# A change to a kernel

A Trainium2 kernel in raw Bass. Each change is traced through the code before it is run; then its result is given, and at the end why.

## The inputs

From the reference program:

~~~python
D_MODEL = 1024
BATCH = 1
SEQ = 256
DEPTH = 1
POOL_WIDTH = D_MODEL // 2
POOL_WINDOWS = (2, 4, 8, 16)
N_POOL_GROUPS = 4
POOL_GROUP = POOL_WIDTH // N_POOL_GROUPS
HEAD_DIM = 64
N_Q_HEADS = (D_MODEL // 2) // HEAD_DIM
N_KV_HEADS = N_Q_HEADS // 4
Q_PER_KV = N_Q_HEADS // N_KV_HEADS
ATTN_WIDTH = N_Q_HEADS * HEAD_DIM
KV_WIDTH = N_KV_HEADS * HEAD_DIM
WINDOW = 128
BLOCK = 128
N_BUCKETS = 32
MAX_DISTANCE = 128
N_EXPERTS = 32
TOP_K = 4
D_FF = D_MODEL
SWIGLU_LIMIT = 7.0
SWIGLU_ALPHA = 1.702
RMS_EPS = 1e-5
IN_WIDTH = POOL_WIDTH + ATTN_WIDTH + 2 * KV_WIDTH + 2 * D_MODEL
SPLITS = (POOL_WIDTH,
          POOL_WIDTH + ATTN_WIDTH,
          POOL_WIDTH + ATTN_WIDTH + KV_WIDTH,
          POOL_WIDTH + ATTN_WIDTH + 2 * KV_WIDTH,
          POOL_WIDTH + ATTN_WIDTH + 2 * KV_WIDTH + D_MODEL)
kernel_name = "hybrid_pool_swa_sink_moe"
_drawn_inputs = setup_inputs
def setup_inputs(seed: int = 0) -> dict:
    key = jax.random.key(seed)
    ks = jax.random.split(key, 20)
    f32 = jnp.float32
    n = lambda k, shape, s: jax.random.normal(k, shape, f32) * s
    return {
        "x": n(ks[0], (BATCH, SEQ, D_MODEL), 1.0),
        "norm1_g": 1.0 + n(ks[1], (DEPTH, D_MODEL), 0.02),
        "w_in": n(ks[2], (DEPTH, D_MODEL, IN_WIDTH), D_MODEL ** -0.5),
        "pool_w": n(ks[3], (DEPTH, N_POOL_GROUPS, POOL_GROUP, POOL_GROUP), POOL_GROUP ** -0.5),
        "pool_scale": 1.0 + n(ks[4], (DEPTH, POOL_WIDTH), 0.02),
        "w_pool_proj": n(ks[5], (DEPTH, POOL_WIDTH, D_MODEL), POOL_WIDTH ** -0.5),
        "sinks": n(ks[6], (DEPTH, N_Q_HEADS), 1.0),
        "w_attn_proj": n(ks[7], (DEPTH, ATTN_WIDTH, D_MODEL), ATTN_WIDTH ** -0.5),
        "w_out": n(ks[8], (DEPTH, D_MODEL, D_MODEL), D_MODEL ** -0.5),
        "norm2_g": 1.0 + n(ks[9], (DEPTH, D_MODEL), 0.02),
        "w_router": n(ks[10], (DEPTH, D_MODEL, N_EXPERTS), D_MODEL ** -0.5),
        "b_router": n(ks[11], (DEPTH, N_EXPERTS), 0.01),
        "w_up": n(ks[12], (DEPTH, N_EXPERTS, D_MODEL, 2 * D_FF), D_MODEL ** -0.5),
        "b_up": n(ks[13], (DEPTH, N_EXPERTS, 2 * D_FF), 0.01),
        "w_down": n(ks[14], (DEPTH, N_EXPERTS, D_FF, D_MODEL), D_FF ** -0.5),
        "b_down": n(ks[15], (DEPTH, N_EXPERTS, D_MODEL), 0.01),
        "rel_bias": n(ks[16], (N_BUCKETS, N_Q_HEADS), 0.5),
        "final_g": 1.0 + n(ks[17], (D_MODEL,), 0.02),
    }
def setup_inputs(seed=0):
    import zlib
    import numpy as np
    out = dict(_drawn_inputs(seed))
    spreads = {}
    factors = {'sinks': 2.829, 'b_up': 8.0, 'b_down': 8.0, 'final_g': 2.871}
    for name, (base, spread) in spreads.items():
        noise = np.random.default_rng([zlib.crc32(name.encode()), seed]).standard_normal(out[name].shape)
        drawn = base * np.exp(spread * noise) if base else spread * noise
        out[name] = __import__('jax').numpy.asarray(drawn.astype(out[name].dtype))
    for name, factor in factors.items():
        out[name] = (out[name] * factor).astype(out[name].dtype)
    return out
~~~

## The kernel

This version passes the check below. Parts that the changes do not touch are left out, as marked.

~~~python
import math
from contextlib import ExitStack
import numpy as np
import concourse.bass as bass
from concourse import mybir
F32 = mybir.dt.float32
I32 = mybir.dt.int32
ALU = mybir.AluOpType
ACT = mybir.ActivationFunctionType
AX = mybir.AxisListType
P = 128
D = 1024
SEQ = 256
TT = SEQ // P
KD = D // P
POOL_WIDTH = 512
POOL_WINDOWS = (2, 4, 8, 16)
NG = len(POOL_WINDOWS)
PAD = max(POOL_WINDOWS)
HEADS, KV_HEADS, HD = 8, 2, 64
ATTN_WIDTH = HEADS * HD
KW = ATTN_WIDTH // P
WINDOW = 128
N_BUCKETS, MAX_DISTANCE = 32, 128
MASKED = -1e30
E, TOP_K = 32, 4
LIMIT, ALPHA, EPS = 7.0, 1.702, 1e-5
SLOTS = P // 2
PASSES = E // 2
ROUNDS = SEQ // SLOTS - 1
LISTED = 16
NJ, CH = 4, 512
CF = CH // 2
UNRANKED = 1024.0
NEVER = -3.0e38
R = 10
SLOT = KD * CH
LANDED = 16
BIAS_PASS = 2
C_U, C_KV, C_Q, C_GP, W_POOL, C_GPA, W_ATTN, C_GA, C_GA2, W_OUT0, W_OUT1 = range(11)
# ... lines 41 to 44 left out
KK, MH = 4, 2
UP_LOADS = 2 * KK
LOADS = UP_LOADS + 2 * MH
EXPERTS_AT = MIXER_LOADS
ALL_LOADS = EXPERTS_AT + PASSES * LOADS - 1
FIRST, LAST = 0, PASSES - 1
# ... lines 51 to 71 left out
def count_landed():
    loads = [len(range(slot, MIXER_LOADS, R)) for slot in range(R)]
    at = {}
    for g, i in ORDER:
        slot = (EXPERTS_AT + position(g, i)) % R
# ... lines 77 to 80 left out
        else:
            loads[slot] += 1
            at[g, i] = slot, loads[slot]
    return at, loads
# ... lines 85 to 91 stand in the diff
         + [("pool0", "act"), ("pool1", "act")]
         + [(f"scores1_{i}", "dve") for i in range(4)] + [(f"scores0_{i}", "dve") for i in range(2)]
         + [(f"gate{j}{half}", "dve") for j in range(LAST_POOL) for half in "ab"]
         + [(f"probsT{i}", "act" if i % 2 else "dve") for i in range(6)]
         + [(f"gate{LAST_POOL}{half}", "dve") for half in "ab"] + [("attn0", "dve"), ("attn1", "dve")]
         + [(f"gate{j}{half}", "dve") for j in range(LAST_POOL + 1, PAIRS) for half in "ab"]
# ... lines 98 to 100 left out
UNIT = {name: n for n, (name, _) in enumerate(UNITS)}
# ... lines 102 to 108 left out
def bucket_map():
    dist = 2 * WINDOW - 1 - np.arange(3 * WINDOW)
    inside = (dist >= 0) & (dist < WINDOW)
    rows = np.zeros((N_BUCKETS + 1, 3 * WINDOW), np.float32)
    rows[t5_bucket(np.clip(dist, 0, None))[inside], np.flatnonzero(inside)] = 1.0
    rows[N_BUCKETS, ~inside] = MASKED
    return rows
def hybrid_block_kernel(nc, x, norm1_g, w_in, pool_w, pool_scale, w_pool_proj, sinks, w_attn_proj,
# ... lines 117 to 122 left out
    with ExitStack() as ctx:
        def sb(name, shape, dt=F32):
            return ctx.enter_context(nc.sbuf_tensor(name, shape, dt))
        def sem(name):
            return ctx.enter_context(nc.semaphore(name))
        ring = sb("ring", [P, R, SLOT])
# ... lines 129 to 131 left out
        hT = h_buf[:, :].rearrange("p (k t) -> p k t", k=KD)
# ... lines 133 to 139 left out
        mixedT = m_buf[:, :].rearrange("p (k t) -> p k t", k=KD)
# ... lines 141 to 143 left out
        pooledT = u_buf[:, 0:NG * SEQ].rearrange("p (g t) -> p g t", g=NG)
# ... lines 145 to 150 left out
        z_buf = sb("z_buf", [P, D])
        zT = z_buf[:, :].rearrange("p (g t) -> p g t", g=NG)
        attnT = z_buf[:, :].rearrange("p (k t) -> p k t", k=KW)
# ... lines 154 to 169 left out
        ones, before = row_buf[:, 0:P], row_buf[:, P:2 * P]
        rows = row_buf[:, 0:P].rearrange("p (e s) -> p e s", e=2)
# ... lines 172 to 190 left out
        gate = sb("gate", [P, TT, E])
# ... lines 192 to 201 left out
        parts = y[:, 0:SEQ]
        g1_rows = y[0:KD, CH:CH + P]
        scores1 = ring[:, 7, 0:2048].rearrange("p (h k) -> p h k", h=HEADS)
        scores0 = ring[:, 7, 2048:3072].rearrange("p (h k) -> p h k", h=HEADS)
        band = ring[:, 8, 0:2048].rearrange("p (h k) -> p h k", h=HEADS)
        xT = ring[:, 8, 2048:4096].rearrange("p (k t) -> p k t", k=KD)
        qT = ring[:, 7, 3072:4096].rearrange("p (k t) -> p k t", k=KW)
        kT = ring[:, 9, 3072:3584].rearrange("p (k t) -> p k t", k=KV_HEADS)
        vv = ring[:, 9, 3584:3840].rearrange("p (t d) -> p t d", t=TT)
        probsT1 = ring[:, 9, 0:2048].rearrange("p (h k q) -> p h k q", h=HEADS, k=2)
        probsT0 = ring[:, 9, 2048:3072].rearrange("p (h q) -> p h q", h=HEADS)
# ... lines 213 to 218 stand in the diff
        fin_g = ring[:, fin_slot, 0:D]
        full = [sem(f"slot{i}_full") for i in range(R)]
        x_loaded = [sem("x0_loaded"), sem("x1_loaded")]
        g2_loaded, g1_turned, g1_ready, w_u_begun = sem("g2_loaded"), sem("g1_turned"), sem("g1_ready"), sem("w_u_begun")
# ... lines 223 to 235 left out
        unit_done = sem("unit_done")
        emptied = {"dve": sem("emptied_by_dve"), "act": sem("emptied_by_act")}
# ... lines 238 to 243 left out
        xT_moved, w_out0_done, first_done = sem("xT_moved"), sem("w_out0_done"), sem("first_done")
        w_rt_ready, deal_ready = sem("w_rt_ready"), sem("deal_ready")
        x1T_ready, x1sq_ready, x1sq_added = sem("x1T_ready"), sem("x1sq_ready"), sem("x1sq_added")
        summed = sem("summed")
# ... lines 248 to 253 stand in the diff
        chosen_ready, gates_ready = sem("chosen_ready"), sem("gates_ready")
        extra_ready = sem("extra_ready")
        up_done, cols_done = sem("up_done"), sem("cols_done")
        glu_ready, lin_ready = sem("glu_ready"), sem("lin_ready")
# ... lines 258 to 278 left out
        def emptied_at(name):
            if name == "rstd_rows":
                return hT_ready, KD
            if name.startswith("outT"):
                return x1T_ready, int(name[4:]) + 5
            if name == "squares":
                return std_ready, 2 * TT
            n = UNIT[name]
            by = UNITS[n][1]
            return emptied[by], sum(b == by for _, b in UNITS[:n + 1])
        def load_at(n):
            return full[n % R], LANDED * (n // R + 1)
# ... lines 291 to 296 left out
        def gate_weights(j):
            at = (GATE_POOL_AT if j <= LAST_POOL else GATE_ATTN_AT) + 2 * (j % (LAST_POOL + 1)) * P
            n = W_IN_LOAD[at // CH]
            wide = CH if n != C_GA2 else CH // 2
# ... lines 301 to 306 stand in the diff
        block = ctx.enter_context(nc.Block())
        @block.sync
        def _(sp):
            def load_w_in(n, c):
                wide = min(CH, w_in_d.shape[1] - c * CH)
                sp.dma_start(ring[:, n % R, 0:KD * wide].rearrange("p (k n) -> p k n", k=KD),
                             w_in_d[:, c * CH:c * CH + wide].rearrange("(k p) n -> p k n", p=P)).then_inc(full[n % R], LANDED)
            def load_rows(n, src):
                sp.dma_start(ring[:, n % R, :].rearrange("p (k n) -> p k n", n=D),
                             src.rearrange("(k p) n -> p k n", p=P)).then_inc(full[n % R], LANDED)
            def load_expert(slot, load, pair):
                dst = ring[:, slot, :]
                if load < UP_LOADS:
                    kk, e = load // 2, load % 2
                    src = w_up_d[bass.ds(pair * 2 + e, 1)].rearrange("e (p k) n -> p (e k n)", p=P)
                    sp.dma_start(dst, src[:, kk * SLOT:(kk + 1) * SLOT]).then_inc(full[slot], LANDED)
                else:
                    m, e = (load - UP_LOADS) // 2, load % 2
                    src = w_down_d[bass.ds(pair * 2 + e, 1), m * CH:(m + 1) * CH, :].rearrange("e (p k) n -> p (e k n)", p=P)
                    sp.dma_start(dst, src).then_inc(full[slot], LANDED)
            def load_two(g, i):
# ... lines 328 to 333 left out
                sp.dma_start(ring[:, slot:slot + 2, :].rearrange("p s n -> p (s n)"), src).then_inc(full[slot], LANDED)
            def load_half(slot, g, load, h, landed):
                part = slice(h * SLOT // 2, (h + 1) * SLOT // 2)
# ... lines 337 to 343 left out
                sp.dma_start(ring[:, slot, part], src[:, part]).then_inc(landed, 16)
            def load_tail():
                src = w_down_d[2 * LAST:2 * LAST + 2, CH:2 * CH, :].rearrange("e (p k) n -> p e k n", p=P)
                pieces = [(slice(0, 2), slice(0, D)), (slice(2, 3), slice(0, D)), (slice(3, 4), slice(0, CH)), (slice(3, 4), slice(CH, D))]
                for (ks, cols), landed in zip(pieces, tail_landed):
                    for e in range(2):
                        dst = ring[:, slot_of(LAST, LOADS - 2 + e), :].rearrange("p (k n) -> p k n", n=D)
                        sp.dma_start(dst[:, ks, cols], src[:, e, ks, cols]).then_inc(landed, 16)
# ... lines 352 to 354 left out
            for h, landed in enumerate((w_u_begun, full[C_U])):
                sp.dma_start(ring[:, C_U, h * SLOT // 2:(h + 1) * SLOT // 2].rearrange("p (k n) -> p k n", n=CH), w_u[h]).then_inc(landed, 16)
# ... lines 357 to 361 left out
            sp.wait_ge(unit_done, UNIT["pool1"] + 1)
            for j in range(NJ):
                sp.dma_start(bup[j * E:(j + 1) * E, :], b_up[0][:, j * CH:(j + 1) * CH]).then_inc(bup_loaded, 16)
# ... lines 365 to 371 left out
            sp.wait_ge(unit_done, UNIT["attn1"] + 1)
# ... lines 373 to 387 left out
            for load in (2, 3, 0, 4, 6, 5, 1, 8, 9, 10):
                slot = slot_of(FIRST, load)
                sp.wait_ge(unit_done, UNIT[last_use[slot]] + 1)
# ... lines 391 to 401 left out
            for g in range(LAST - 1):
# ... lines 403 to 413 left out
                if g == FIRST:
# ... lines 415 to 428 left out
                    rows = ((g + 1, 6, (down_done, 1), up3_landed), (g + 1, UP_LOADS, (down_done, MH), down0_landed),
# ... lines 430 to 465 left out
            for t in range(TT):
                sp.wait_ge(result1_ready, t + 1)
                sp.dma_start(out_d[t][:, CH:D], result[:, t, CH:D]).then_inc(stored, 16)
            sp.wait_ge(stored, 16 * 4)
        @block.gpsimd
        def _(pool):
# ... lines 472 to 486 left out
            pool.wait_ge(*emptied_at("bias_rows"))
# ... lines 488 to 492 left out
            for step in range(NG):
                if step == 0:
                    pool.wait_ge(*emptied_at("u1"))
                else:
                    pool.wait_ge(summed, step)
                dst, far = sums[step % 2], 1 << step
                nc.gpsimd.tensor_tensor(dst[:, step:NG, PAD:], src[:, step:NG, PAD:],
                                        src[:, step:NG, PAD - far:PAD + SEQ - far], ALU.add).then_inc(summed, 1)
# ... lines 501 to 524 stand in the diff
                pool.wait_ge(cols_done, NJ)
                nc.gpsimd.tensor_scalar(acc[:, t, :].rearrange("p (q k) -> p k q", k=KD), x1r[:, t, :].rearrange("p (k q) -> p k q", k=KD),
                                        std[:, t:t + 1], None, ALU.mult).then_inc(x1_ready, 1)
            pool.wait_ge(extra_ready, 1)
            extras = pool.value_load(n_extra[0:1, 0:1], min_val=0, max_val=LISTED)
            pool.wait_ge(fin_loaded, 16)
            def scale_by_g(t):
                pool.wait_ge(added, (extras + PASSES - 1) * 4 + (t - 3))
                nc.gpsimd.tensor_tensor(result[:, t, 0:CH], acc[:, t, 0:CH], fin_g[:, 0:CH], ALU.mult).then_inc(scaled_ready, 1)
            scale_by_g(0)
            pool.wait_ge(ss_ready, TT)
            nc.gpsimd.tensor_scalar(late_bias, ss_half[:, :, 0], 1.0 / D, EPS, ALU.mult, ALU.add).then_inc(late_ready, 1)
# ... lines 537 to 539 left out
            nc.gpsimd.tensor_scalar(result[:, 0, 0:CH], result[:, 0, 0:CH], rstd[:, 0:1], None, ALU.mult).then_inc(first0_ready, 1)
        @block.scalar
        def _(act):
# ... lines 543 to 552 left out
            for t in range(TT):
                act.wait_ge(x_loaded[t], 16)
                link(nc.scalar.activation(squares[:, t, :], acc[:, t, :], ACT.Square, accum_out=ss[:, t:t + 1]))
                nc.scalar.activation(std[:, t:t + 1], ss[:, t:t + 1], ACT.Sqrt, bias=eps,
                                     scale=1.0 / D).then_inc(std_ready, 1)
            for m in range(4):
                act.wait_ge(unit_done, UNIT[f"xT{m}"] + 1)
                nc.scalar.copy(xT[:, 2 * m:2 * m + 2, :].rearrange("p k t -> p (k t)"), bank[UNIT[f"xT{m}"] % 8][:, :]).then_inc(emptied["act"], 1)
# ... lines 561 to 567 left out
            for i in range(2):
                act.wait_ge(unit_done, UNIT[f"q{i}"] + 1)
                nc.scalar.mul(qT[:, 2 * i:2 * i + 2, :].rearrange("p k (b q) -> p (k b) q", q=P),
                              bank[UNIT[f"q{i}"] % 8][:, :].rearrange("p (b q) -> p b q", q=P)[:, :, ::-1],
                              HD ** -0.5).then_inc(emptied["act"], 1)
            act.wait_ge(psc_loaded, 16)
            for i in range(2):
                act.wait_ge(unit_done, UNIT[f"pool{i}"] + 1)
# ... lines 576 to 578 left out
                ins.then_inc(emptied["act"], 1)
# ... lines 580 to 585 left out
            def gate_sigmoid(j):
                act.wait_ge(pre_ready, j + 1)
                nc.scalar.activation(pre[j % 2], pre[j % 2], ACT.Sigmoid).then_inc(sig_ready, 1)
            for j in range(LAST_POOL):
                gate_sigmoid(j)
            for i in range(1, 6, 2):
                u = UNIT[f"probsT{i}"]
                act.wait_ge(unit_done, u + 1)
                dst = probsT1[:, 2 * i:2 * i + 2] if i < 4 else probsT0[:, 4 * (i - 4):4 * (i - 4) + 4]
                dst = dst.rearrange("p h k q -> p (h k q)") if i < 4 else dst.rearrange("p h q -> p (h q)")
                nc.scalar.copy(dst, bank[u % 8][:, :]).then_inc(emptied["act"], 1)
            for j in range(LAST_POOL, PAIRS):
                gate_sigmoid(j)
            act.wait_ge(unit_done, UNIT[f"gate{PAIRS - 1}b"] + 1)
# ... lines 600 to 611 left out
            for j in range(4):
                t, half = j % 2, j // 2
# ... lines 614 to 674 left out
            for t, ready in enumerate((first0_ready, result0_ready)):
                act.wait_ge(ready, 1)
                act.dma_start(out_d[t][:, 0:CH], result[:, t, 0:CH]).then_inc(stored, 16)
        @block.tensor
        def _(pe):
            def begin(name):
                n = UNIT[name]
                if n >= 8:
                    pe.wait_ge(*emptied_at(UNITS[n - 8][0]))
# ... lines 684 to 690 left out
            nc.tensor.matmul(bank[UNIT["u0"]][:, 0:KD], g1_rows, ident[0:KD, 0:KD], start=True, stop=True).then_inc(g1_turned, 1)
            keep_warm(bank[UNIT["u1"]], 4)
            bs = [begin(f"xT{m}") for m in range(4)]
            for t in range(TT):
                pe.wait_ge(x_loaded[t], 16)
                for k in range(KD):
                    ins = nc.tensor.transpose(bs[k // 2][:, (k % 2) * SEQ + t * P:(k % 2) * SEQ + (t + 1) * P],
                                              acc[:, t, k * P:(k + 1) * P], ident[:, :])
                    if t == TT - 1 and k % 2 == 1:
                        ins.then_inc(unit_done, 1)
# ... lines 701 to 705 left out
            ins.then_inc(unit_done, 1)
            pe.wait_ge(bias_in_loaded, 32)
            b = begin("bias_rows")
            nc.tensor.matmul(b[0:HEADS, 0:3 * WINDOW], rel, bmap, start=True, stop=True).then_inc(unit_done, 1)
# ... lines 710 to 717 left out
            for k in range(KD):
                if k == 0:
                    pe.wait_ge(w_u_begun, 16)
                if k == KD // 2:
                    pe.wait_ge(*load_at(C_U))
                pe.wait_ge(hT_ready, k + 1)
                for c in range(4):
                    ins = nc.tensor.matmul(us[c // 2][:, (c % 2) * SEQ:(c % 2 + 1) * SEQ], chunk(C_U)[:, k, c * P:(c + 1) * P], hT[:, k, :],
                                           start=(k == 0 and c % 2 == 0), stop=(k == KD - 1), skip_group_check=True)
                    if k == KD - 1 and c % 2 == 1:
                        ins.then_inc(unit_done, 1)
            pe.wait_ge(*load_at(C_KV))
# ... lines 730 to 735 left out
            ins.then_inc(unit_done, 1)
            pe.wait_ge(*load_at(C_Q))
            for i in range(2):
# ... lines 739 to 741 left out
                ins.then_inc(unit_done, 1)
            pe.wait_ge(pw_loaded, 16)
            pe.wait_ge(z_ready, 1)
            for i in range(2):
                b = begin(f"pool{i}")
                for g in (2 * i, 2 * i + 1):
                    ins = nc.tensor.matmul(b[:, (g % 2) * SEQ:(g % 2 + 1) * SEQ], pwt[:, g, :], zT[:, g, :], start=True, stop=True)
                ins.then_inc(unit_done, 1)
            pe.wait_ge(*emptied_at("q1"))
            pe.wait_ge(*emptied_at("kv"))
            for blk, keys, groups in ((1, 2 * WINDOW, ((0, 1, 2, 3), (4, 5, 6, 7))), (0, WINDOW, (tuple(range(8)),))):
                for n, hs in enumerate(groups):
                    bs = [begin(f"scores{blk}_{2 * n + odd}") for odd in range(2)]
                    for at, h in enumerate(hs):
                        lo = HD * (h % 2)
                        ins = nc.tensor.matmul(bs[h % 2][:, (at // 2) * keys:(at // 2 + 1) * keys],
                                               qT[lo:lo + HD, h // 2, blk * P:(blk + 1) * P],
                                               kT[lo:lo + HD, h // 4, 0:keys], start=True, stop=True)
# ... lines 760 to 804 stand in the diff
                b = begin(f"probsT{i}")
                if i == 0:
                    pe.wait_ge(probs_ready, 1)
                for n in range(4):
# ... lines 809 to 813 left out
                ins.then_inc(unit_done, 1)
            gate_pair(LAST_POOL)
            for i in range(2):
                b = begin(f"attn{i}")
                if i == 0:
                    pe.wait_ge(*emptied_at("probsT4"))
                    pe.wait_ge(*emptied_at("probsT5"))
                for hp in (2 * i, 2 * i + 1):
                    at = (hp % 2) * SEQ
# ... lines 823 to 829 left out
                ins.then_inc(unit_done, 1)
# ... lines 831 to 837 left out
            pe.wait_ge(*load_at(W_OUT0))
            for k in range(4):
                pe.wait_ge(mixed_ready, k + 1)
# ... lines 841 to 867 left out
            def turn_back(j, ks):
                t, half = j % 2, j // 2
# ... lines 870 to 873 left out
            pe.wait_ge(*load_at(W_OUT1))
            pe.wait_ge(mixed_ready, KD)
            for c in range(KD):
# ... lines 877 to 880 left out
                ins.then_inc((first_done, unit_done)[c // 4], 1)
# ... lines 882 to 933 left out
            def turn_hid(g, m, pairs, apart=False):
# ... lines 935 to 937 left out
                for c in range(4):
                    part = hid[:, 4 * m + c::KD] if pairs else hid[:, m * CH + c:(m + 1) * CH:4]
# ... lines 940 to 1154 left out
            with pe.If(extras > 0):
                with pe.Fori(0, extras) as t:
                    def slot_load(load):
                        slot = extra_slots[load]
                        landed = LANDED_LOADS[slot]
                        pe.wait_ge(full[slot], t * (LANDED * extra_slots.count(slot))
# ... lines 1161 to 1170 left out
        def _(dve):
# ... lines 1172 to 1176 left out
            def unit(name):
                dve.wait_ge(unit_done, UNIT[name] + 1)
                return bank[UNIT[name] % 8]
            def empties(ins):
                ins.then_inc(emptied["dve"], 1)
            def invert_std(t, first):
                dve.wait_ge(std_ready, first + t + 1)
                nc.vector.reciprocal(rstd[:, t:t + 1], std[:, t:t + 1]).then_inc(rstd_ready, 1)
            dve.wait_ge(g1_turned, 1)
            nc.vector.tensor_copy(g1, bank[UNIT["u0"]][:, 0:KD]).then_inc(g1_ready, 1)
            dve.wait_ge(consts, 4)
            for t in range(TT):
                invert_std(t, 0)
                dve.wait_ge(rstd_ready, t + 1)
                nc.vector.tensor_scalar(diag[:, t, :], ident[:, :], rstd[:, t:t + 1], None, ALU.mult).then_inc(diag_ready, 1)
            dve.wait_ge(g1_ready, 1)
            b = unit("rstd_rows")
            for k in range(KD):
                dve.wait_ge(*emptied_at(f"xT{k // 2}"))
# ... lines 1196 to 1209 left out
            for i in range(2):
                b = unit(f"u{i}")
                empties(nc.vector.tensor_copy(uT[:, 2 * i:2 * i + 2, PAD:], b[:, :].rearrange("p (g t) -> p g t", g=2)))
            h_low, h_high = hT[:, 0:KD // 2, :], hT[:, KD // 2:KD, :]
            t1, t2, t3, t4 = (hT_sums[:, i] for i in range(4))
            nc.vector.tensor_tensor(t1, h_low[:, :, P:SEQ], h_low[:, :, 0:P], ALU.subtract).then_inc(hT_sums_ready, 1)
            nc.vector.tensor_tensor(t3, h_high[:, :, P:SEQ], h_low[:, :, P:SEQ], ALU.subtract).then_inc(hT_sums_ready, 1)
            dve.wait_ge(hT_sums_ready, 1)
            nc.vector.tensor_tensor(t2, h_high[:, :, P:SEQ], t1, ALU.subtract).then_inc(hT_sums_ready, 1)
            dve.wait_ge(hT_sums_ready, 3)
            nc.vector.tensor_tensor(t4, t2, h_high[:, :, 0:P], ALU.subtract).then_inc(hT_sums_ready, 1)
            b = unit("kv")
            for kv in range(KV_HEADS):
                for half in range(2):
                    nc.vector.tensor_copy(kT[half * HD:(half + 1) * HD, kv, :], b[kv * HD:(kv + 1) * HD, 0:SEQ])
            empties(nc.vector.tensor_copy(vv.rearrange("p t d -> p (t d)"), b[:, SEQ:2 * SEQ]))
            dve.wait_ge(summed, NG)
            dve.wait_ge(*emptied_at("u1"))
            for g, w in enumerate(POOL_WINDOWS):
                nc.vector.scalar_tensor_tensor(zT[:, g, :], sums[g % 2][:, g, PAD:], 1.0 / w, uT[:, g, PAD:], ALU.mult, ALU.subtract)
# ... lines 1230 to 1235 stand in the diff
                h0 = 4 * (n // 2) + n % 2
                empties(nc.vector.tensor_tensor(scores1[:, h0:h0 + 3:2, :], b[:, :].rearrange("p (h k) -> p h k", h=2),
                                                band[:, h0:h0 + 3:2, :], ALU.add))
            for n in range(2):
                b = unit(f"scores0_{n}")
                empties(nc.vector.tensor_tensor(scores0[:, n:HEADS:2, :], b[:, :].rearrange("p (h k) -> p h k", h=4),
# ... lines 1242 to 1298 stand in the diff
            nc.vector.tensor_tensor(scores0, scores0, stat[:, 4, 0, :].unsqueeze(2).broadcast_to([P, HEADS, WINDOW]), ALU.mult)
            read_second(1)
            nc.vector.tensor_tensor(scores1, scores1, stat[:, 4, 1, :].unsqueeze(2).broadcast_to([P, HEADS, 2 * WINDOW]),
                                    ALU.mult).then_inc(probs_ready, 1)
# ... lines 1303 to 1331 stand in the diff
            dve.wait_ge(router_loaded, 32)
            dve.wait_ge(g2_loaded, 16)
            nc.vector.tensor_tensor(w_rt, w_rt, g2.unsqueeze(2).broadcast_to([P, KD, E]), ALU.mult).then_inc(w_rt_ready, 1)
            nc.vector.tensor_copy(deal.rearrange("p (k q) -> p k q", k=KD), ident[:, :].rearrange("p (q k) -> p k q", k=KD)).then_inc(deal_ready, 1)
            dve.wait_ge(xT_moved, 2)
            for c in range(KD):
                b = bank[UNIT[f"outT{c % 4}"] % 8]
                if c < 4:
                    dve.wait_ge(first_done, c + 1)
                else:
                    dve.wait_ge(unit_done, UNIT[f"outT{c - 4}"] + 1)
                nc.vector.tensor_tensor(x1T[:, c, :], x1T[:, c, :], b[:, (c // 4) * SEQ:(c // 4 + 1) * SEQ], ALU.add).then_inc(x1T_ready, 1)
                if 1 <= c < KD - 1:
# ... lines 1345 to 1347 left out
                    nc.vector.tensor_tensor(sq_sum, sq_sum, x1sq[c % 2], ALU.add).then_inc(x1sq_added, 1)
                if c == 6:
                    dve.wait_ge(parts_done, 1)
                    nc.vector.tensor_copy(parts, bank[UNIT["logits"] % 8][:, 0:SEQ]).then_inc(parts_copied, 1)
# ... lines 1352 to 1359 left out
            dve.wait_ge(*emptied_at("logits"))
# ... lines 1361 to 1367 left out
            nc.vector.tensor_tensor(dist_max, logits, top[:, :, 0:1].broadcast_to([P, TT, E]), ALU.subtract).then_inc(centred, 1)
# ... lines 1369 to 1372 left out
            dve.wait_ge(*emptied_at("ranks"))
# ... lines 1374 to 1380 left out
            def build_spread(g, pair):
                two = bass.ds(pair * 2, 2)
                dve.wait_ge(pick_ready, g + 1)
                nc.vector.tensor_tensor(spread4, pick4, gate[:, :, two].unsqueeze(3).broadcast_to([P, TT, 2, SLOTS]),
                                        ALU.mult).then_inc(spread_ready, 1)
            def build_rows(pair):
                nc.vector.tensor_copy(rows, ident_e[:, bass.ds(pair * 2, 2)].unsqueeze(2).broadcast_to([P, 2, SLOTS])).then_inc(rows_ready, 1)
# ... lines 1388 to 1393 left out
            def add(q, b):
                t, n = q % 2, q // 2
                nc.vector.tensor_tensor(acc[:, t, n * CH:(n + 1) * CH], acc[:, t, n * CH:(n + 1) * CH], b[:, :], ALU.add).then_inc(added, 1)
# ... lines 1397 to 1408 left out
            def copy_y1(g, banks=down_banks):
                dve.wait_ge(down_done, g * MH + MH)
                for i in range(2):
                    part = slice(i * CF, (i + 1) * CF)
                    nc.vector.tensor_copy(y[:, CH + part.start:CH + part.stop], banks[1][:, part]).then_inc(y1_copied, 1)
# ... lines 1414 to 1461 left out
            count, code_i, round_i = extra[:, 192:193], extra[:, 208:224].bitcast(I32), extra[:, 224:240].bitcast(I32)
            nc.vector.tensor_scalar(code, ids0[:, 0:n_codes], -1.0, n_codes - UNRANKED, ALU.mult, ALU.add)
            dve.wait_ge(*emptied_at("served"))
            both = served[:, :].rearrange("p (g e) -> p g e", e=2)
            link(nc.vector.tensor_tensor(fuller, both[:, :, 0], both[:, :, 1], ALU.max))
            for r in range(ROUNDS):
                part = slice(r * PASSES, (r + 1) * PASSES)
# ... lines 1469 to 1525 left out
~~~

## The check

Each version is built for the chip and then run in the instruction-level simulator with its race detector on. The run must end, and the outputs must be finite and agree with the reference within bounds. A version can fail by a data race, a semaphore race, a deadlock, NaN or inf, wrong values, a read of memory that it has not written, or a refusal by the build. The simulator fills memory that was never written with NaN and refuses most reads of bytes that still belong to an earlier tile.

## Change 1, to the kernel above

~~~diff
--- before.py
+++ after.py
@@ -85,7 +85,7 @@
 LANDED_AT, LANDED_LOADS = count_landed()
 PAIRS = 2 * (KD // 2)
 LAST_POOL = KD // 2 - 1
-PRODUCTS = 4
+PRODUCTS = 5
 UNITS = ([(f"xT{m}", "act") for m in range(4)]
          + [("rstd_rows", "hT"), ("bias_rows", "dve")]
          + [("u0", "dve"), ("u1", "dve"), ("kv", "dve"), ("q0", "act"), ("q1", "act")]
@@ -213,6 +213,8 @@
         sums = [ring[:, 9, n * 1088:(n + 1) * 1088].rearrange("p (g t) -> p g t", g=NG) for n in range(2)]
         hT_sums = ring[:, C_U % R, 0:2048].rearrange("p (i k t) -> p i k t", i=4, k=KD // 2)
         w_sums = ring[:, C_Q % R, 0:2048].rearrange("p (i k n) -> p i k n", i=4, k=KD // 2)
+        rhs_sums = [ring[:, C_U % R, 2048 + n * D:2048 + (n + 1) * D].rearrange("p (i k t) -> p i k t", i=4, k=KW // 2) for n in range(2)]
+        proj_sums = ring[:, C_Q % R, 3072:4096].rearrange("p (i k n) -> p i k n", i=4, k=KW // 2)
         pre = [ring[:, C_Q % R, 2048 + n * CH:2048 + (n + 1) * CH] for n in range(2)]
         result = x1r
         fin_slot = ALL_LOADS % R
@@ -248,6 +250,7 @@
         z_ready, negmax_ready = sem("z_ready"), sem("negmax_ready")
         exp_ready, probs_ready = sem("exp_ready"), sem("probs_ready")
         sig_ready, mixed_ready = sem("sig_ready"), sem("mixed_ready")
+        rhs_sums_ready, mix_done = sem("rhs_sums_ready"), sem("mix_done")
         hT_sums_ready, w_sum_ready, product_done = sem("hT_sums_ready"), sem("w_sum_ready"), sem("product_done")
         sum_read, pre_ready = sem("sum_read"), sem("pre_ready")
         centred, expd_ready = sem("centred"), sem("expd_ready")
@@ -301,6 +304,13 @@
             w = ring[:, n % R, 0:KD * wide].rearrange("p (k n) -> p k n", k=KD)
             low, high = slice(0, KD // 2), slice(KD // 2, KD)
             first, second = (slice(at % CH + c * P, at % CH + (c + 1) * P) for c in range(2))
+            return n, (w[:, low, first], w[:, high, first], w[:, low, second], w[:, high, second])
+        def proj_weights(j):
+            c = 2 * (j % (LAST_POOL + 1))
+            n = W_POOL if j <= LAST_POOL else W_ATTN
+            w = ring[:, n % R, :].rearrange("p (k n) -> p k n", n=D)
+            low, high = slice(0, KW // 2), slice(KW // 2, KW)
+            first, second = slice(c * P, (c + 1) * P), slice((c + 1) * P, (c + 2) * P)
             return n, (w[:, low, first], w[:, high, first], w[:, low, second], w[:, high, second])
         def slot_of(g, i):
             return (EXPERTS_AT + position(g, i)) % R
@@ -501,24 +511,32 @@
                 src = dst
             for j in range(PAIRS):
                 n, (a11, a12, a21, a22) = gate_weights(j)
+                n_proj, (p11, p12, p21, p22) = proj_weights(j)
                 s1, s2, s3, s4 = (w_sums[:, i] for i in range(4))
+                r1, r2, r3, r4 = (proj_sums[:, i] for i in range(4))
                 if j == 0:
                     pool.wait_ge(unit_done, UNIT["q1"] + 1)
                 pool.wait_ge(*load_at(n))
                 if j >= 1:
                     pool.wait_ge(product_done, PRODUCTS * (j - 1) + 2)
                 nc.gpsimd.tensor_tensor(s1, a21, a22, ALU.add).then_inc(w_sum_ready, 1)
-                pool.wait_ge(w_sum_ready, 4 * j + 1)
+                pool.wait_ge(*load_at(n_proj))
+                nc.gpsimd.tensor_tensor(r1, p21, p22, ALU.add).then_inc(w_sum_ready, 1)
+                pool.wait_ge(w_sum_ready, 8 * j + 1)
                 if j >= 1:
                     pool.wait_ge(product_done, PRODUCTS * (j - 1) + 3)
                 nc.gpsimd.tensor_tensor(s2, s1, a11, ALU.subtract).then_inc(w_sum_ready, 1)
-                pool.wait_ge(w_sum_ready, 4 * j + 2)
+                pool.wait_ge(w_sum_ready, 8 * j + 2)
+                nc.gpsimd.tensor_tensor(r2, r1, p11, ALU.subtract).then_inc(w_sum_ready, 1)
+                pool.wait_ge(w_sum_ready, 8 * j + 4)
                 if j >= 1:
                     pool.wait_ge(product_done, PRODUCTS * (j - 1) + 4)
                 nc.gpsimd.tensor_tensor(s3, a11, a21, ALU.subtract).then_inc(w_sum_ready, 1)
+                nc.gpsimd.tensor_tensor(r3, p11, p21, ALU.subtract).then_inc(w_sum_ready, 1)
                 if j >= 1:
                     pool.wait_ge(unit_done, UNIT[f"gate{j - 1}b"] + 1)
                 nc.gpsimd.tensor_tensor(s4, a12, s2, ALU.subtract).then_inc(w_sum_ready, 1)
+                nc.gpsimd.tensor_tensor(r4, p12, r2, ALU.subtract).then_inc(w_sum_ready, 1)
             for t in range(TT):
                 pool.wait_ge(begun_copied, 1)
                 pool.wait_ge(*emptied_at("back3"))
@@ -760,45 +778,53 @@
                         if at >= len(hs) - 2:
                             ins.then_inc(unit_done, 1)
             def gate_pair(j):
-                w_load, rhs, rhs_ready = (W_POOL, pooledT, "pool1") if j <= LAST_POOL else (W_ATTN, attnT, "attn1")
-                w_proj = ring[:, w_load % R, :].rearrange("p (k n) -> p k n", n=D)
                 n, (a11, a12, a21, a22) = gate_weights(j)
+                n_proj, (p11, p12, p21, p22) = proj_weights(j)
                 s1, s2, s3, s4 = (w_sums[:, i] for i in range(4))
+                r1, r2, r3, r4 = (proj_sums[:, i] for i in range(4))
                 t1, t2, t3, t4 = (hT_sums[:, i] for i in range(4))
-                b11, b21, b22 = hT[:, 0:KD // 2, 0:P], hT[:, KD // 2:KD, 0:P], hT[:, KD // 2:KD, P:SEQ]
+                rhs, of = (pooledT, 0) if j <= LAST_POOL else (attnT, 1)
+                q1, q2, q3, q4 = (rhs_sums[of][:, i] for i in range(4))
+                low, high = slice(0, KD // 2), slice(KD // 2, KD)
+                b11, b21, b22 = hT[:, low, 0:P], hT[:, high, 0:P], hT[:, high, P:SEQ]
+                low, high = slice(0, KW // 2), slice(KW // 2, KW)
+                c11, c21, c22 = rhs[:, low, 0:P], rhs[:, high, 0:P], rhs[:, high, P:SEQ]
                 a, b = begin(f"gate{j}a"), begin(f"gate{j}b")
-                x, y_, z, v = a[:, 0:P], a[:, P:2 * P], b[:, 0:P], b[:, P:2 * P]
+                x, y_, px, py = (a[:, i * P:(i + 1) * P] for i in range(4))
+                z, v, pz, pv = (b[:, i * P:(i + 1) * P] for i in range(4))
                 def product(dst, w, rows, opens, closes=True):
-                    for k in range(KD // 2):
-                        ins = nc.tensor.matmul(dst, w[:, k, :], rows[:, k, :], start=(opens and k == 0), stop=(closes and k == KD // 2 - 1),
+                    count = w.shape[1]
+                    for k in range(count):
+                        ins = nc.tensor.matmul(dst, w[:, k, :], rows[:, k, :], start=(opens and k == 0), stop=(closes and k == count - 1),
                                                skip_group_check=True)
                     return ins
-                def project_other(dst, c):
-                    if c == 0:
-                        pe.wait_ge(*load_at(w_load))
-                        pe.wait_ge(*emptied_at(rhs_ready))
-                    for k in range(KW):
-                        ins = nc.tensor.matmul(dst, w_proj[:, k, c * P:(c + 1) * P], rhs[:, k, :], start=False, stop=(k == KW - 1),
-                                               skip_group_check=True)
-                    return ins
-                c = 2 * (j % (LAST_POOL + 1))
                 pe.wait_ge(*load_at(n))
-                product(x, a11, b11, opens=True, closes=False).then_inc(product_done, 1)
+                product(x, a11, b11, opens=True, closes=False)
+                if j in (0, LAST_POOL + 1):
+                    pe.wait_ge(*load_at(n_proj))
+                    pe.wait_ge(*emptied_at("pool1" if j == 0 else "attn1"))
+                product(px, p11, c11, opens=False, closes=False).then_inc(product_done, 1)
                 pe.wait_ge(hT_sums_ready, 4)
-                pe.wait_ge(w_sum_ready, 4 * j + 1)
-                product(z, s1, t1, opens=True).then_inc(product_done, 1)
-                product(v, a22, t4, opens=False)
+                pe.wait_ge(w_sum_ready, 8 * j + 1)
+                product(z, s1, t1, opens=True)
+                pe.wait_ge(rhs_sums_ready, 4 * (of + 1))
+                pe.wait_ge(w_sum_ready, 8 * j + 2)
+                product(pz, r1, q1, opens=False).then_inc(product_done, 1)
                 pe.wait_ge(sum_read, 2 * j + 1)
                 product(x, a12, b21, opens=False)
-                project_other(a[:, SEQ:2 * SEQ], c)
-                pe.wait_ge(w_sum_ready, 4 * j + 2)
-                product(y_, s2, t2, opens=False, closes=False).then_inc(product_done, 1)
-                project_other(b[:, SEQ:2 * SEQ], c + 1)
+                product(px, p12, c21, opens=False)
+                pe.wait_ge(w_sum_ready, 8 * j + 4)
+                product(y_, s2, t2, opens=False, closes=False)
+                product(py, r2, q2, opens=False, closes=False).then_inc(product_done, 1)
+                product(v, a22, t4, opens=False)
+                product(pv, p22, q4, opens=False)
                 pe.wait_ge(sum_read, 2 * j + 2)
-                pe.wait_ge(w_sum_ready, 4 * j + 3)
-                product(y_, s3, t3, opens=False).then_inc(product_done, 1)
-                pe.wait_ge(w_sum_ready, 4 * j + 4)
-                product(x, s4, b22, opens=True).then_inc(unit_done, 2)
+                pe.wait_ge(w_sum_ready, 8 * j + 6)
+                product(y_, s3, t3, opens=False)
+                product(py, r3, q3, opens=False).then_inc(product_done, 1)
+                pe.wait_ge(w_sum_ready, 8 * j + 8)
+                product(x, s4, b22, opens=True).then_inc(product_done, 1)
+                product(px, r4, c22, opens=True).then_inc(unit_done, 2)
             for j in range(LAST_POOL):
                 gate_pair(j)
             for i in range(6):
@@ -1230,6 +1256,17 @@
                 ins = nc.vector.tensor_tensor(head[:, g, :], sums[g % 2][:, g, PAD:2 * PAD], inv_cnt[:, g, :], ALU.mult)
             link(ins)
             nc.vector.tensor_tensor(zT[:, :, 0:PAD], head[:, :, :], uT[:, :, PAD:2 * PAD], ALU.subtract).then_inc(z_ready, 1)
+            def sum_rhs(rhs, of):
+                low, high = rhs[:, 0:KW // 2, :], rhs[:, KW // 2:KW, :]
+                q1, q2, q3, q4 = (rhs_sums[of][:, i] for i in range(4))
+                nc.vector.tensor_tensor(q1, low[:, :, P:SEQ], low[:, :, 0:P], ALU.subtract).then_inc(rhs_sums_ready, 1)
+                nc.vector.tensor_tensor(q3, high[:, :, P:SEQ], low[:, :, P:SEQ], ALU.subtract).then_inc(rhs_sums_ready, 1)
+                dve.wait_ge(rhs_sums_ready, 4 * of + 1)
+                nc.vector.tensor_tensor(q2, high[:, :, P:SEQ], q1, ALU.subtract).then_inc(rhs_sums_ready, 1)
+                dve.wait_ge(rhs_sums_ready, 4 * of + 3)
+                nc.vector.tensor_tensor(q4, q2, high[:, :, 0:P], ALU.subtract).then_inc(rhs_sums_ready, 1)
+            dve.wait_ge(*emptied_at("pool1"))
+            sum_rhs(pooledT, 0)
             dve.wait_ge(band_loaded, 16)
             for n in range(4):
                 b = unit(f"scores1_{n}")
@@ -1242,57 +1279,68 @@
                                                 band[:, n:HEADS:2, WINDOW:], ALU.add))
             def regions(j):
                 a, b = bank[UNIT[f"gate{j}a"] % 8], bank[UNIT[f"gate{j}b"] % 8]
-                return a[:, 0:P], a[:, P:2 * P], b[:, 0:P], b[:, P:2 * P]
+                return [t[:, i * P:(i + 1) * P] for t in (a, b) for i in range(4)]
+            def other(j):
+                c = 2 * (j % (LAST_POOL + 1))
+                if j <= LAST_POOL:
+                    return mixedT[:, c:c + 2, :].rearrange("p k t -> p (k t)")
+                return y[:, (j % 2) * CH:(j % 2 + 1) * CH]
             def read_first(j):
-                x, y_, z, v = regions(j)
+                x, y_, px, py, z, v, pz, pv = regions(j)
+                p, o = pre[j % 2], other(j)
                 dve.wait_ge(product_done, PRODUCTS * j + 1)
                 if j >= 2:
-                    dve.wait_ge(*emptied_at(f"gate{j - 2}b"))
-                nc.vector.tensor_copy(pre[j % 2][:, 2 * P:3 * P], x).then_inc(sum_read, 1)
+                    dve.wait_ge(mix_done, j - 1)
+                nc.vector.tensor_copy(p[:, 2 * P:3 * P], x)
+                nc.vector.tensor_copy(o[:, 2 * P:3 * P], px).then_inc(sum_read, 1)
             def read_second(j):
-                x, y_, z, v = regions(j)
-                p = pre[j % 2]
+                x, y_, px, py, z, v, pz, pv = regions(j)
+                p, o = pre[j % 2], other(j)
                 dve.wait_ge(product_done, PRODUCTS * j + 3)
                 dve.wait_ge(sum_read, 2 * j + 1)
                 nc.vector.tensor_copy(p[:, 0:P], x)
-                nc.vector.tensor_tensor(p[:, P:2 * P], p[:, 2 * P:3 * P], y_, ALU.add).then_inc(sum_read, 1)
-            def read_third(j):
-                x, y_, z, v = regions(j)
-                p = pre[j % 2]
-                dve.wait_ge(unit_done, UNIT[f"gate{j}b"] + 1)
-                dve.wait_ge(sum_read, 2 * j + 2)
+                nc.vector.tensor_tensor(p[:, P:2 * P], p[:, 2 * P:3 * P], y_, ALU.add)
+                nc.vector.tensor_copy(o[:, 0:P], px)
+                nc.vector.tensor_tensor(o[:, P:2 * P], o[:, 2 * P:3 * P], py, ALU.add).then_inc(sum_read, 1)
+            def finish(p, x, y_, z, v):
                 nc.vector.tensor_tensor(p[:, 3 * P:4 * P], p[:, 2 * P:3 * P], y_, ALU.add)
                 link(nc.vector.tensor_tensor(p[:, P:2 * P], p[:, P:2 * P], z, ALU.add))
                 nc.vector.tensor_tensor(p[:, 2 * P:3 * P], p[:, 3 * P:4 * P], v, ALU.subtract)
                 nc.vector.tensor_tensor(p[:, P:2 * P], p[:, P:2 * P], x, ALU.add)
-                nc.vector.tensor_tensor(p[:, 3 * P:4 * P], p[:, 3 * P:4 * P], z, ALU.add).then_inc(pre_ready, 1)
+                return nc.vector.tensor_tensor(p[:, 3 * P:4 * P], p[:, 3 * P:4 * P], z, ALU.add)
+            def read_third(j):
+                x, y_, px, py, z, v, pz, pv = regions(j)
+                dve.wait_ge(unit_done, UNIT[f"gate{j}b"] + 1)
+                dve.wait_ge(sum_read, 2 * j + 2)
+                finish(pre[j % 2], x, y_, z, v).then_inc(pre_ready, 1)
+            def read_other(j):
+                x, y_, px, py, z, v, pz, pv = regions(j)
+                finish(other(j), px, py, pz, pv).then_inc(emptied["dve"], 2)
             def mix(j):
                 c = 2 * (j % (LAST_POOL + 1))
-                p = pre[j % 2]
+                p, o = pre[j % 2], other(j)
+                both = mixedT[:, c:c + 2, :].rearrange("p k t -> p (k t)")
                 dve.wait_ge(sig_ready, j + 1)
-                for half in range(2):
-                    b = unit(f"gate{j}{'ab'[half]}")
-                    part = p[:, half * SEQ:(half + 1) * SEQ]
-                    if j <= LAST_POOL:
-                        empties(nc.vector.tensor_tensor(mixedT[:, c + half, :], part, b[:, SEQ:2 * SEQ], ALU.mult))
-                    else:
-                        empties(nc.vector.tensor_tensor(part, part, b[:, SEQ:2 * SEQ], ALU.mult))
-                if j > LAST_POOL:
-                    dve.wait_ge(*emptied_at(f"gate{j}b"))
-                    both = mixedT[:, c:c + 2, :].rearrange("p k t -> p (k t)")
-                    nc.vector.tensor_tensor(both, both, p, ALU.add).then_inc(mixed_ready, 2)
+                dve.wait_ge(*emptied_at(f"gate{j}b"))
+                if j <= LAST_POOL:
+                    nc.vector.tensor_tensor(both, o, p, ALU.mult).then_inc(mix_done, 1)
+                else:
+                    nc.vector.tensor_tensor(o, o, p, ALU.mult).then_inc(mix_done, 1)
+                    dve.wait_ge(mix_done, j + 1)
+                    nc.vector.tensor_tensor(both, both, o, ALU.add).then_inc(mixed_ready, 2)
             dve.wait_ge(sinks_loaded, 16)
             dve.wait_ge(*emptied_at("scores0_1"))
             read_first(0)
             nc.vector.tensor_reduce(stat[:, 0, 0, :], scores0, AX.X, ALU.max)
             link(nc.vector.tensor_reduce(stat[:, 0, 1, :], scores1, AX.X, ALU.max))
+            read_second(0)
             sink2 = snk.unsqueeze(1).broadcast_to([P, 2, HEADS])
             link(nc.vector.tensor_tensor(stat[:, 0], stat[:, 0], sink2, ALU.max))
             nc.vector.tensor_tensor(stat[:, 2], sink2, stat[:, 0], ALU.subtract)
             nc.vector.tensor_scalar(stat[:, 1], stat[:, 0], -1.0, None, ALU.mult).then_inc(negmax_ready, 1)
-            read_second(0)
             read_third(0)
             read_first(1)
+            read_other(0)
             dve.wait_ge(exp_ready, 1)
             link(nc.vector.tensor_tensor(stat[:, 3], stat[:, 3], stat[:, 2], ALU.add))
             link(nc.vector.reciprocal(stat[:, 4], stat[:, 3]))
@@ -1303,29 +1351,35 @@
             mix(0)
             read_third(1)
             read_first(2)
+            read_other(1)
             mix(1)
             read_second(2)
             read_third(2)
-            mix(2)
+            read_other(2)
             for i in range(0, 6, 2):
                 b = unit(f"probsT{i}")
                 dst = probsT1[:, 2 * i:2 * i + 2] if i < 4 else probsT0[:, 4 * (i - 4):4 * (i - 4) + 4]
                 dst = dst.rearrange("p h k q -> p (h k q)") if i < 4 else dst.rearrange("p h q -> p (h q)")
                 empties(nc.vector.tensor_copy(dst, b[:, :]))
             read_first(LAST_POOL)
+            mix(LAST_POOL - 1)
             read_second(LAST_POOL)
             read_third(LAST_POOL)
-            mix(LAST_POOL)
+            read_other(LAST_POOL)
             for i in range(2):
                 b = unit(f"attn{i}")
                 empties(nc.vector.tensor_copy(attnT[:, 2 * i:2 * i + 2, :].rearrange("p k (b q) -> p (k b) q", q=P),
                                               b[:, :].rearrange("p (b q) -> p b q", q=P)[:, :, ::-1]))
+            dve.wait_ge(*emptied_at("attn1"))
+            sum_rhs(attnT, 1)
             for j in range(LAST_POOL + 1, PAIRS):
                 read_first(j)
                 if j > LAST_POOL + 1:
-                    mix(j - 1)
+                    read_other(j - 1)
+                mix(j - 1)
                 read_second(j)
                 read_third(j)
+            read_other(PAIRS - 1)
             mix(PAIRS - 1)
             dve.wait_ge(unit_done, UNIT[f"gate{PAIRS - 1}b"] + 1)
             nc.vector.tensor_copy(x1T[:, 0:KD // 2, :], xT[:, 0:KD // 2, :]).then_inc(xT_moved, 1)
~~~

### Trace

1. The diff in order.
 - `PRODUCTS` goes 4 to 5.
 - New views: `rhs_sums` (slot of `C_U`, columns 2048:4096) and `proj_sums` (slot of `C_Q`, 3072:4096).
 - New semaphores `rhs_sums_ready` and `mix_done`, and helper `proj_weights`.
 - GPSIMD: four more sums r1..r4 per pair, and `w_sum_ready` counts 8 per pair.
 - TensorE: `gate_pair` replaces `project_other` by a second seven-product scheme in px, py (bank a) and pz, pv (bank b).
 - VectorE: `sum_rhs`, `other`, split reads, `read_other`, a new `mix`, and a new call order.

2. Views. `SLOT` = 8 × 512 = 4096. `rhs_sums[0]` is 2048:3072 and `rhs_sums[1]` is 3072:4096, each 4·2·128 = 1024. `hT_sums` ends at 2048. In slot `C_Q`, `w_sums` is 0:2048, `pre` is 2048:3072, `proj_sums` is 3072:4096. No two of these overlap.

3. Do the new views land on weights still in use? `C_U` is read only by the u products, and VectorE has passed `unit("u1")` before `sum_rhs`. `C_Q` is read up to q1, and GPSIMD waits `unit_done` at `UNIT["q1"] + 1` at j = 0. Both orders are printed. The later load `W_OUT1` = 10 falls in slot 0; its wait is left out. The slot held `hT_sums` through t3 of pair 7 already, and the last q read, `product(py, r3, q3)`, directly follows t3's product and carries the same fourth `product_done` step.

4. GPSIMD counts. For j = 0 the increments are s1=1, r1=2, s2=3, r2=4, s3=5, r3=6, s4=7, r4=8. s2 waits 1, r2 waits 2, s4 and r4 come after the wait for 4. For j = 7 the base is 56 and the last is 64. TensorE waits 8j+1 for s1, +2 for r1, +4 for s2 and r2, +6 for s3 and r3, +8 for s4 and r4. Every operand is covered.

5. Can GPSIMD overwrite a sum still being read? `product_done` steps in a pair are 1 after px·p11, 2 after pz·r1, 3 after py·r2, 4 after py·r3, 5 after x·s4. For j = 1 the waits are 2, 3, 4, then `unit_done` of gate0b, which sits on px·r4. For j = 7 they are 32, 33, 34. Each r follows the wait that covers its last read. The Trainium skill (TensorE) states that matmuls complete in program order, so the step on the later product covers the earlier one.

6. PSUM bits. The x·a11 start clears bank a, and px with `opens=False` overwrites clear columns. z's start clears bank b, and pz, v, pv then overwrite. y_·s2 and py·r2 overwrite, and s3, r3 add. Does the late x·s4 start harm px, py or y_? The Trainium skill (PSUM) says that a start clears bits over the bank and keeps data; all four regions have finished adding by then, and px·r4 starts anew. After x finishes, the px start only clears bits. Numerically harmless.

7. Bank collisions. `read_first` reads x and px in bank a while TensorE writes z and pz in bank b; x·a12 waits `sum_read` 2j+1, now on the second copy. `read_second` reads bank a after step 3 while v and pv go to bank b; y_·s3 waits 2j+2, on the last of four reads. After that VectorE reads only past `unit_done`. Ordered for j = 0, 4 and 7 alike.

8. Bank release. `read_other` adds 2 to `emptied["dve"]` after the last pz read. Program order is scores, others 0, 1, 2, probsT0/2/4, other 3, attn0/1, others 4 to 7, the same as the vector entries of `UNITS`. gate3a is unit 31 and needs unit 23 (gate2a), released before the probsT copies. gate6a is 39 and needs 31. Counts agree.

9. Arithmetic. `p12` is the high half of the first block, as a12 is. q1 = B12−B11, q3 = B22−B12, q2 = B22−q1, q4 = q2−B21, the same signs as t1..t4. `finish` gives the four quadrants as first/second block by token half, matching the (k t) layout of `mixedT[:, c:c+2]`. `count` is 2 for the projection, so `KW` = 4 chunks are all used. Each vector instruction has one PSUM input.

10. Where does `other` write? Pools write `mixedT` chunks c, c+1, disjoint per pair, final product in place. Attention pairs use halves of `y`; `g1_rows` in `y` was read before `g1_turned`, which VectorE awaited, and `parts` is written later by VectorE. m_buf is now written from `read_first(0)`, sooner than before; any alias of it or of `y` is in left-out lines.

11. Same-engine reads. `read_second` waits `sum_read` 2j+1 for both copies. `read_third` waits 2j+2 before `finish`, whose `link` orders its first results, and `read_other` follows it. `mix` waits `emptied_at(f"gate{j}b")` and `sig_ready`; the attention add waits `mix_done` j+1. `pre` reuse: `read_first(2)` needs 1 after `mix(0)`, `read_first(4)` needs 3 after `mix(2)`, `read_first(7)` needs 6 after `mix(5)`. `mixed_ready` reaches 8.

12. Deadlock. `sum_rhs(pooledT, 0)` waits ScalarE's pool1 copy, which needs TensorE's pool1 and `z_ready`, already issued. Pair 4 waits `rhs_sums_ready` 8, given before `read_first(4)`. `read_second(0)` before `negmax_ready` needs only `sum_read` 1 and GPSIMD's first sums with the `W_POOL` load. `mix(2)` before `read_second(3)` needs `sig_ready` 3, which ScalarE issues before its probsT copies. `mix(3)` needs the fourth, after copies that TensorE has fed. No cycle appears.

13. Moved waits: load and readiness of the right operand stay at j = 0 and 4, now ahead of px·p11, and TensorE order carries them onward. Nothing is left unguarded in print. The riskiest access is px read and overwritten in bank a, closed by `sum_read`. Left-out aliases remain the residue; the forecast is a pass.

Verdict before the run: it passes the check (chance of passing: 85 in 100).

### Result

The version passed the check.

## Why change 1 passed

A near version failed with a data race:

~~~text
RaceCondition: Single-core race (core 0)
READ(z_buf) without proper synchronization with prior op WRITE(z_buf) which is DVE instruction #133, but this READ is only synchronized with DVE instructions through #129.
Prior Instruction I-5039 : DVE TensorCopy wait:S[unit_done]>=34 out=[dt.float32@z_buf_set:[[1024, 128], [1, 512]]] in=[dt.float32@bank1_set+127:[[512, 128], [128, 4], [-1, 128]]]  update:S[emptied_by_dve]++1
Current Instruction I-5042 : DVE TensorTensor out=[dt.float32@ring_set+3072:[[40960, 128], [1, 256]]] in=[dt.float32@z_buf_set+128:[[1024, 128], [256, 2], [1, 128]], dt.float32@z_buf_set:[[1024, 128], [256, 2], [1, 128]]] op=AluOpType.subtract  update:S[rhs_sums_ready]++1
~~~

From that version to this one:

~~~diff
--- before.py
+++ after.py
@@ -1371,4 +1371,5 @@
                 empties(nc.vector.tensor_copy(attnT[:, 2 * i:2 * i + 2, :].rearrange("p k (b q) -> p (k b) q", q=P),
                                               b[:, :].rearrange("p (b q) -> p b q", q=P)[:, :, ::-1]))
+            dve.wait_ge(*emptied_at("attn1"))
             sum_rhs(attnT, 1)
             for j in range(LAST_POOL + 1, PAIRS):
~~~

The easiest place to break is the hand-over from the two attention copies to `sum_rhs(attnT, 1)`. Copies `attn0` and `attn1` write `attnT` in `z_buf`; the next VectorE instructions read it back. The line that keeps this right is `dve.wait_ge(*emptied_at("attn1"))`. It waits on the count that the `attn1` copy raises, and that copy comes after the `attn0` copy in the same loop, so both are covered.

The near version differs only by that line. Its message names a TensorCopy into `z_buf` that waits `unit_done` at 34, which is `attn0` (unit 33, bank 1). The reader is a subtract of `z_buf` into `ring_set+3072`, which is q1 of `rhs_sums[1]`. Both halves of that read lie in the 512 columns just written, and VectorE was synchronized only through #129, before #133. TensorE's own wait on `attn1` in `gate_pair(4)` orders nothing for VectorE.

The deciding rule comes from the message: on VectorE, a read of what the same engine wrote needs a wait that covers its producer, or an explicit drain. The Trainium skill's VectorE page agrees that program order does not make a same-engine read-after-write safe. It also measured that one intervening VectorE instruction removes the staleness, and here the `attn1` copy intervenes, so harm on a chip is unclear (not run).

The trace in hindsight. No step quotes the wait before `sum_rhs(attnT, 1)`. Step 11, on same-engine reads, passes over it, and step 13 names px in bank a as the riskiest access, so the main risk was not closed. Steps 4 to 8 close the sums, bits and banks, and recount correctly.

Step 9, "Each vector instruction has one PSUM input", is false: `sum_rhs` and `mix` have none, so the count is at most one.

Step 12, "needs only `sum_read` 1 and GPSIMD's first sums with the `W_POOL` load", is false: TensorE's third step also waits `hT_sums_ready` 4 and `rhs_sums_ready` 4, both raised earlier by VectorE, so no cycle follows.

Steps 3 and 10 left the `W_OUT1` load wait and buffer aliases to left-out lines; the pass settles them for the simulator.

To carry over. When a change adds a VectorE reader of data that VectorE has just written, find before the first read the wait that covers the producing copy, or an explicit drain; a wait for the same data on another engine does not serve by itself.
